# A change to a kernel

A Trainium2 kernel in Tile for eight cores. Each change is traced through the code before it is run; then its result is given, and at the end why.

## The inputs

From the reference program:

~~~python
D_MODEL = 1024
BATCH = 1
SEQ = 256
DEPTH = 2
HEAD_DIM = 64
H_A = 4
H_B = 4
H_C = 8
D_MIX = (H_A + H_B + H_C) * HEAD_DIM
IDX_HEADS = 8
IDX_DIM = 64
TOPK_MAX = 256
DILATIONS = ((128, 1), (512, 4), (2048, 16))
Q_BLOCK = 128
D_FF = 2816
N_MOD = 9
IN_COLS = 3 * D_MIX + IDX_HEADS * IDX_DIM + IDX_DIM + IDX_HEADS
EPS = 1e-6
kernel_name = 'hybrid_dsa_stickbreak_dilated_macaron_adaln'
_drawn_inputs = setup_float32
def setup_float32(seed: int = 0) -> dict:
    key = jax.random.key(0)
    ks = jax.random.split(key, 24)
    f32 = jnp.float32
    L, D = DEPTH, D_MODEL
    def nrm(k, shape, scale):
        return jax.random.normal(k, shape, f32) * scale
    def gain(k, shape):
        return 1.0 + 0.05 * jax.random.normal(k, shape, f32)
    return {
        'x': nrm(ks[0], (BATCH, SEQ, D), 1.0),
        'c': nrm(ks[1], (BATCH, D), 1.0),
        'w_ada': nrm(ks[2], (L, D, N_MOD * D), 0.5 * D ** -0.5),
        'b_ada': nrm(ks[3], (L, N_MOD * D), 0.02),
        'norm_ffn1': gain(ks[4], (L, D)),
        'w_gate1': nrm(ks[5], (L, D, D_FF), D ** -0.5),
        'w_up1': nrm(ks[6], (L, D, D_FF), D ** -0.5),
        'w_down1': nrm(ks[7], (L, D_FF, D), D_FF ** -0.5),
        'norm_mix': gain(ks[8], (L, D)),
        'w_in': nrm(ks[9], (L, D, IN_COLS), D ** -0.5),
        'qn_a': gain(ks[10], (L, HEAD_DIM)),
        'kn_a': gain(ks[11], (L, HEAD_DIM)),
        'qn_c': gain(ks[12], (L, HEAD_DIM)),
        'kn_c': gain(ks[13], (L, HEAD_DIM)),
        'g_out': gain(ks[14], (L, D_MIX)),
        'w_out': nrm(ks[15], (L, D_MIX, D), D_MIX ** -0.5),
        'norm_ffn2': gain(ks[16], (L, D)),
        'w_gate2': nrm(ks[17], (L, D, D_FF), D ** -0.5),
        'w_up2': nrm(ks[18], (L, D, D_FF), D ** -0.5),
        'w_down2': nrm(ks[19], (L, D_FF, D), D_FF ** -0.5),
    }
def setup_float32(seed=0):
    import zlib
    import numpy as np
    out = dict(_drawn_inputs(seed))
    spreads = {}
    factors = {'norm_ffn1': 3.479,
     'qn_a': 6.543,
     'kn_a': 7.548,
     'qn_c': 5.5,
     'kn_c': 6.939,
     'norm_ffn2': 4.286}
    for name, (base, spread) in spreads.items():
        noise = np.random.default_rng([zlib.crc32(name.encode()), seed]).standard_normal(out[name].shape)
        drawn = base * np.exp(spread * noise) if base else spread * noise
        out[name] = jnp.asarray(drawn.astype(out[name].dtype))
    for name, factor in factors.items():
        out[name] = (out[name] * factor).astype(out[name].dtype)
    return out
def setup_inputs():
    return {k: jnp.asarray(v).astype(jnp.bfloat16) for k, v in setup_float32(0).items()}
~~~

## The kernel

This version passes the check below. Parts that the changes do not touch are left out, as marked.

~~~python
import contextlib
import numpy as np
import concourse.bass as bass
from concourse import mybir
BF = mybir.dt.bfloat16
H16 = mybir.dt.float16
F32 = mybir.dt.float32
I32 = mybir.dt.int32
ALU = mybir.AluOpType
ACT = mybir.ActivationFunctionType
AX = mybir.AxisListType
GROUPS = [list(range(8))]
CORES = ("core_a", "core_b", "hbm")
NEG = -1.0e30
DEPTH = 4
EPS = 1e-6
MB = [(0, 128), (128, 128), (256, 96)]
def input_shard_spec():
    return {
        "x": (None, None, CORES),
        "c": (None, CORES),
        "w_ada": (None, CORES, None),
# ... lines 23 to 33 left out
def _consts():
# ... lines 35 to 37 left out
    T = np.arange(256)
# ... lines 39 to 49 left out
    def split(b):
        b = np.maximum(b, -60000.0)
        hi = b.astype(np.float16)
        return np.stack([hi, (b - hi.astype(np.float32)).astype(np.float16)], axis=-2)
    ba = np.zeros((8, 128, 256), np.float32)
    bc = np.zeros((8, 128, 384), np.float32)
    cnt = (dist <= 128) * 1 + (dist % 4 == 0) * 1 + (dist % 16 == 0) * 1
    cnt = np.where(causal, cnt, 0)
    lc = np.where(cnt > 0, np.log(np.maximum(cnt, 1)), NEG).astype(np.float32)
    for r in range(8):
# ... lines 60 to 62 left out
        full = np.where(cnt > 0, -sc[r] * dist, 0).astype(np.float32) + lc
        bc[r, :, 0:128] = full[0:128, 0:128]
        bc[r, :, 128:384] = full[128:256]
    c["biasa"] = split(ba)
    c["biasc"] = split(bc)
    mb = np.where(dist > 0, 0, -30000.0).astype(np.float16)[:, ::-1]
    c["maskb"] = np.ascontiguousarray(mb).reshape(2, 128, 256)
# ... lines 70 to 74 left out
def kernel(tc, ins, outs):
    ET = mybir.EngineType
    with tc.manual_schedule(engines={ET.PE, ET.DVE, ET.Activation, ET.SP}):
        _body(tc, ins, outs[0])
def _body(tc, ins, out):
    nc = tc.nc
    cn = {k: nc.inline_tensor(v, name="c_" + k) for k, v in _consts().items()}
    with contextlib.ExitStack() as es:
# ... lines 83 to 85 left out
        def mm_tile(shape, dt=F32, name="mm"):
            return ps.tile(shape, dt, name=name, tag="mm", bufs=6)
        def sm_tile(shape, dt=F32, name="sm"):
            return ps.tile(shape, dt, name=name, tag="sm", bufs=2)
        def tmp(shape, dt, name, bufs=1):
            return rot.tile(shape, dt, name=name, tag=name, bufs=bufs)
        def mm(*a, **k):
            return nc.tensor.matmul(*a, **k)
        SYNC = mybir.DependencyInfo(mybir.DependencyClass.Sync, mybir.DependencyReason.DATA)
        chain = []
        todo = []
        def start(dst, src, after=None):
            i = nc.sync.dma_start(out=dst, in_=src)
            if after is not None:
                tc.add_manual_dep(i.ins, after.ins.name, SYNC, reason="gate")
            if len(chain) >= DEPTH:
                tc.add_manual_dep(i.ins, chain[-DEPTH].ins.name, SYNC, reason="pace")
            chain.append(i)
        def dma(dst, src):
            todo.append((dst, src))
        def issue(n=None, after=None):
            n = len(todo) if n is None else n
            for dst, src in todo[:n]:
                start(dst, src, after)
            del todo[:n]
        rows = pool.tile([64, 128], BF, name="rows")
        nc.vector.memset(rows[:], 0.0)
        ada = {0: pool.tile([128, 9216], BF, name="ada0"), 1: None}
        def load_ada(l, m0, m1):
            dma(ada[l][:, m0 * 1024:m1 * 1024], ins["w_ada"][l][:, m0 * 1024:m1 * 1024])
        def load_const(name, shape, src, dt):
            t = pool.tile(shape, dt, name=name)
            dma(t[:], src)
            return t
        crow = pool.tile([1, 128], BF, name="crow")
        nc.sync.dma_start(out=crow[:], in_=ins["c"][:, :])
        scr = pool.tile([128, 1], F32, name="scr")
        scr2 = pool.tile([128, 1], F32, name="scr2")
        nc.vector.memset(scr[:], 1.0)
        one = pool.tile([1, 1], BF, name="one")
        nc.vector.memset(one[:], 1.0)
        def table(fn):
            nc.scalar.activation(scr2[:], scr[:], fn)
# ... lines 129 to 134 left out
        ident16 = pool.tile([128, 128], H16, name="ident16")
        identb = pool.tile([128, 128], BF, name="identb")
        identf = pool.tile([128, 128], F32, name="identf")
        nc.sync.dma_start(out=ident16[:], in_=cn["ident16"][:, :])
        x0 = pool.tile([128, 2, 128], BF, name="x0")
# ... lines 140 to 145 left out
        cond = pool.tile([128, 1], H16, name="cond")
        nc.scalar.activation(cond[:], pc_[:], ACT.Silu)
        nc.vector.tensor_copy(identb[:], ident16[:])
        def load_gu(l, i):
            r = []
            for n, nm in (("wg", "w_gate"), ("wu", "w_up")):
                t = pool.tile([128, 8, 352], BF, name=f"{n}{l}{i}", tag=n, bufs=2)
                s = ins[f"{nm}{i}"][l].rearrange("(j p) f -> p j f", p=128)
                for a in range(2):
                    dma(t[:, 4 * a:4 * a + 4], s[:, 4 * a:4 * a + 4])
                r.append(t)
            return r
        def load_down(l, i):
            d = pool.tile([128, 3, 1024], BF, name=f"wd{l}{i}", tag="wd", bufs=2)
            for b in range(2):
                dma(d[:, b, :], ins[f"w_down{i}"][l][b * 128:b * 128 + 128, :])
            dma(d[0:96, 2, :], ins[f"w_down{i}"][l][256:352, :])
            return d
        def alloc_in(l):
            return (pool.tile([128, 8, 648], BF, name=f"wi{l}"), pool.tile([128, 8, 512], BF, name=f"wh{l}"))
        def load_heads(l, cols):
            for dst, off, idx in cols:
                dma(win[l][1][:, :, dst:dst + 64], ins["w_in"][l][:, bass.ds(idx * 64 + off, 64)].rearrange("(j p) f -> p j f", p=128))
        def load_v(l):
            load_heads(l, ((256, 512, hd), (320, 1864, hd), (384, 3144, pid)))
        def load_in(l, part):
            w = ins["w_in"][l]
            ti, th = win[l]
            if part == 0:
                s = w[:, 768:1352].rearrange("(j p) f -> p j f", p=128)
                for a in range(4):
                    dma(ti[:, 2 * a:2 * a + 2, 0:512], s[:, 2 * a:2 * a + 2, 0:512])
                load_heads(l, ((448, 1352, hd),))
            else:
                dma(ti[:, :, 576:648], w[:, 1280:1352].rearrange("(j p) f -> p j f", p=128))
                dma(ti[:, :, 512:576], w[:, bass.ds(hd * 64 + 1608, 64)].rearrange("(j p) f -> p j f", p=128))
                load_heads(l, ((0, 0, hd), (64, 2120, pid), (128, 256, hd), (192, 2632, pid)))
        def load_out(l):
            t = pool.tile([128, 12, 128], BF, name=f"wo{l}")
            dma(t[0:64, 0:8], ins["w_out"][l][512:1024, :].rearrange("(k p) f -> p k f", p=64))
            dma(t[64:128, 0:8], ins["w_out"][l][0:512, :].rearrange("(k p) f -> p k f", p=64))
            dma(t[0:64, 8:12], ins["w_out"][l][0:256, :].rearrange("(k p) f -> p k f", p=64))
            return t
# ... lines 189 to 201 left out
        cst = pool.tile([128, 1], BF, name="cst")
        nc.vector.memset(cst[:], 1.0 / 1024)
        zlim = pool.tile([128, 2], F32, name="zlim")
        nc.vector.memset(zlim[:, 0:1], 640.0)
        nc.vector.memset(zlim[:, 1:2], 80.0)
        phalf = pool.tile([128, 8], F32, name="phalf")
        nc.vector.memset(phalf[:], -0.5)
        gsc = pool.tile([128, 3], F32, name="gsc")
        nc.vector.memset(gsc[:], 0.5)
        nc.vector.memset(gsc[:, 1:2], 1.0)
        cmean = pool.tile([128, 128], BF, name="cmean")
        nc.vector.memset(cmean[:], 1.0 / 128)
        wz = pool.tile([128, 512], H16, name="wz")
        nc.vector.memset(wz[:], 0.0)
        def warm(n):
            t = mm_tile([128, 512], name="warm")
            for i in range(n):
                mm(t[:], lhsT=ident16[:], rhs=wz[:], start=True, stop=True)
        def exchange(dst, src, stream, **kw):
            with tc.collective(replica_groups=GROUPS, shared_outs=[dst], sems=1, stream=stream) as cc:
                (recv,) = cc.sems
                inc = cc.remote_dma_broadcast_einops(dst, src, remote_sem=recv, **kw)
                cc.wait_inc(recv, inc, acquire=[dst])
        def gather(dst, src, stream):
            exchange(dst, src, stream, repeat="R p f -> S p R f")
        def a2a(dst, src, stream):
            exchange(dst, src, stream, rearrange="R p S f -> S p R f")
        md = {l: pool.tile([128, 9], F32, name=f"md{l}") for l in range(2)}
        gain = {l: pool.tile([128, 3], F32, name=f"gain{l}") for l in range(2)}
        gates = {l: pool.tile([128, 3], F32, name=f"gate{l}") for l in range(2)}
        mods_mm = []
        def mods_mms(l, ms, p, i0, i1):
            for i, m in enumerate(ms[i0:i1], i0):
                for b in range(8):
                    x = mm(p[:, i, b:b + 1], lhsT=ada[l][:, m * 1024 + b * 128:m * 1024 + b * 128 + 128], rhs=cond[:], start=True, stop=True)
            return x
        def mods_send(l, ms, name, p=None, i0=0):
            nm = len(ms)
            if p is None:
                p = sm_tile([128, nm, 8], name="pm" + name)
            mods_mm.append(mods_mms(l, ms, p, i0, nm))
            ms_ = pool.tile([128, 8, nm], F32, name="ms" + name)
            nc.scalar.copy(ms_[:], p[:].rearrange("p m b -> p b m"))
            mr = pool.tile([128, 8, nm], F32, name="mr" + name)
            a2a(mr[:], ms_[:], "M")
            return mr
        def mods_recv(l, mr, nm, name, spans):
            red = pool.tile([128, nm], F32, name="red" + name)
            first = nc.vector.tensor_reduce(out=red[:], in_=mr[:].rearrange("p r m -> p m r"), axis=AX.X, op=ALU.add)
            o = 0
            for a, b in spans:
                nc.vector.tensor_add(md[l][:, a:b], red[:, o:o + b - a], colt[:, l * 9 + a:l * 9 + b])
                o += b - a
            return first
        def gain_cols(l, s0, s1):
            nc.vector.scalar_tensor_tensor(out=gain[l][:, s0:s1], in0=md[l][:, 3 * s0 + 1:3 * s1 - 1:3], scalar=1.0,
                                           in1=colt[:, 18 + 2 * s0 + l:17 + 2 * s1 + l:2], op0=ALU.add, op1=ALU.mult)
        def gate_cols(l, s0, s1):
            nc.vector.tensor_mul(gates[l][:, s0:s1], md[l][:, 3 * s0 + 2:3 * s1:3], gsc[:, s0:s1])
        mra = mods_send(0, [0, 1], "a")
        issue(2, mods_mm[-1])
        PW = 132
        def col_pay():
            return tmp([128, PW], H16, "pay", 4)
        xT = [pool.tile([128, 128], F32, name=f"xT{h}") for h in range(2)]
# ... lines 267 to 271 left out
        colt = pool.tile([128, 32], F32, name="colt")
        sq0 = []
        for h in range(2):
            nc.vector.tensor_copy(xT[h][:], xp[:, h * 128:(h + 1) * 128])
            sq0.append(tmp([128, 128], BF, "sq", 2))
            nc.scalar.activation(sq0[h][:], xT[h][:], ACT.Square)
        nc.vector.tensor_copy(colt[:], rt[:])
        nc.vector.tensor_copy(identf[:], ident16[:])
        pay0 = [col_pay() for _ in range(2)]
        def x_pre(l, s):
            pay = col_pay()
            nc.gpsimd.tensor_copy(pay[:, 128:130], md[l][:, 3 * s:3 * s + 1].to_broadcast([128, 2]))
            return pay
        def x_first(l, s, h, pay):
            sq = tmp([128, 128], BF, "sq", 2)
            nc.scalar.activation(sq[:], xT[h][:], ACT.Square)
            nc.scalar.mul(pay[:, 0:128], xT[h][:], gain[l][:, s:s + 1])
            return pay, sq
        def x_send(ctx, h, rcv):
            pay, sq = ctx
            st = sm_tile([128, 1], name="st")
            mm(st[:], lhsT=sq[:], rhs=cst[:], start=True, stop=True)
            x = nc.vector.tensor_scalar(out=pay[:, 130:132].bitcast(F32), in0=st[:], scalar1=EPS / 8, scalar2=None, op0=ALU.add)
            gather(rcv[:, h].bitcast(I32), pay[:].bitcast(I32), "AB"[h])
            return x
        sh = {}
        def shift_cols(l):
            p = pool.tile([128, 2], H16, name=f"shp{l}")
            nc.vector.tensor_copy(p[:], md[l][:, 3:4].to_broadcast([128, 2]))
            sh[l] = pool.tile([128, 8, 2], H16, name=f"sh{l}")
            gather(sh[l][:].bitcast(I32), p[:].bitcast(I32), "M")
        def new_rcv(l, s):
            return pool.tile([128, 2, 8, PW], H16, name=f"rcv{l}{s}", tag=f"rcv{s}")
        def residual(p, l, s, h):
            nc.vector.scalar_tensor_tensor(out=xT[h][:], in0=p, scalar=gates[l][:, s:s + 1], in1=xT[h][:], op0=ALU.mult, op1=ALU.add)
        def ffn(l, i, s, rcv, nxt, prev, loads=(0, 0, 0, 0, 0), hook=None):
# ... lines 308 to 311 left out
            def r_first(h):
                ms = tmp([128, 1], F32, "msf", 2)
                nc.vector.tensor_reduce(out=ms[:], in_=rcv[:, h, :, 130:132].bitcast(F32).rearrange("p k c -> p c k"), axis=AX.X, op=ALU.add)
                rc = tmp([128, 1], F32, "rcf", 2)
                nc.gpsimd.tensor_tensor(out=rc[:], in0=ms[:], in1=phalf[:, 0:1], op=ALU.pow)
                return rc
            P, T, SG, BC = {}, {}, {}, {}
            def gu_mm(h, b, q):
                o, n = MB[b]
                m = 128 if h else 129
                P[h, b, q] = mm_tile([128, m], name="pgu")
                w = (wg, wu)[q]
                xs = [mm(P[h, b, q][0:n, :], lhsT=w[:, j, o:o + n], rhs=rcv[:, h, j, 0:m], start=(j == 0), stop=(j == 7)) for j in range(8)]
                return xs[0]
            def rbcast(h, rc):
                rp = sm_tile([128, 128], name="rp")
                mm(rp[:], lhsT=rc[:].to_broadcast([128, 128]), rhs=identf[:], start=True, stop=True)
                rb[h] = tmp([128, 128], F32, "rbf", 2)
                nc.scalar.copy(rb[h][:], rp[:])
            def g_evac(h, b):
                n = MB[b][1]
                p = P[h, b, 0]
                T[h, b] = t1 = tmp([128, 2, 128], F32, "t1", 3)
                SG[h, b] = sg = tmp([128, 128], F32, "sg", 3)
                if h == 0:
                    BC[b] = tmp([128, 2], F32, "bcol", 4)
                    nc.vector.tensor_copy(BC[b][0:n, 0:1], p[0:n, 128:129])
                nc.vector.tensor_mul(t1[0:n, 0, :], p[0:n, 0:128], rb[h][0:n, :])
                nc.scalar.activation(sg[0:n, :], t1[0:n, 0, :], ACT.Silu, bias=BC[b][0:n, 0:1])
            def u_evac(h, b):
                n = MB[b][1]
                p = P[h, b, 1]
                nc.vector.tensor_mul(T[h, b][0:n, 1, :], p[0:n, 0:128], rb[h][0:n, :])
                if h == 0:
                    nc.vector.tensor_copy(BC[b][0:n, 1:2], p[0:n, 128:129])
            def hidden(h, b):
                n = MB[b][1]
                nc.vector.scalar_tensor_tensor(out=hid[h][0:n, b, :], in0=T[h, b][0:n, 1, :], scalar=BC[b][0:n, 1:2],
                                               in1=SG[h, b][0:n, :], op0=ALU.add, op1=ALU.mult)
            def down(h):
                snd = tmp([128, 8, 128], H16, "snd", 2)
                p = [mm_tile([128, 2, 128], name="pd") for _ in range(4)]
                for b, (o, n) in enumerate(MB):
                    for r in range(8):
                        mm(p[r // 2][:, r % 2, :], lhsT=d[0:n, b, r * 128:(r + 1) * 128], rhs=hid[h][0:n, b, :],
                           start=(b == 0 and r % 2 == 0), stop=(b == 2), skip_group_check=True)
                for r in range(4):
                    x = (nc.scalar.copy if r % 2 else nc.vector.tensor_copy)(snd[:, 2 * r:2 * r + 2, :], p[r][:])
                issue(loads[2 + 2 * h], x)
                rs = pool.tile([128, 8, 128], H16, name=f"rs{l}{i}{h}", tag=f"rs{i}{h}")
                a2a(rs[:], snd[:], "AB"[h])
                return rs
            def finish(h, rs):
                if nxt is None:
                    def last():
                        po = mm_tile([128, 128], name="po")
                        mm(po[:], lhsT=xT[h][:], rhs=identf[:], start=True, stop=False)
                        for k in range(8):
                            mm(po[:], lhsT=rs[:, k, :], rhs=dgate[:], start=False, stop=(k == 7))
                        xo = tmp([128, 128], BF, "xo", 2)
                        nc.vector.tensor_copy(xo[:], po[:])
                        gather(fin[:, h], xo[:], "AB"[h])
                        nc.sync.dma_start(out=out[0, h * 128:(h + 1) * 128, :], in_=fin[:, h].rearrange("p r f -> p (r f)"))
                    return last, lambda: None
                nl, ns, nr = nxt
                box = []
                def a():
                    acc = mm_tile([128, 128], name="acc")
                    for k in range(8):
                        mm(acc[:], lhsT=ident16[:], rhs=rs[:, k, :], start=(k == 0), stop=(k == 7))
                    pay = x_pre(nl, ns)
                    residual(acc[:], l, s, h)
                    box.append(x_first(nl, ns, h, pay))
                def b():
                    return x_send(box[0], h, nr)
                return a, b
            rc = r_first(0)
            issue(loads[0], gu_mm(0, 0, 0))
            gu_mm(0, 0, 1)
            gu_mm(0, 1, 0)
            rbcast(0, rc)
            g_evac(0, 0)
            u_evac(0, 0)
            prev[0]()
            gu_mm(0, 2, 0)
            g_evac(0, 1)
            hidden(0, 0)
            gu_mm(0, 1, 1)
            issue(loads[1], prev[1]())
            u_evac(0, 1)
            g_evac(0, 2)
            hidden(0, 1)
            gu_mm(0, 2, 1)
            u_evac(0, 2)
            hidden(0, 2)
            if nxt is None:
                dgate = tmp([128, 128], H16, "dgate")
                nc.vector.tensor_scalar(out=dgate[:], in0=ident16[:], scalar1=gates[l][:, s:s + 1], scalar2=None, op0=ALU.mult)
            fA = finish(0, down(0))
            rc = r_first(1)
            post = hook() if hook else None
            gu_mm(1, 0, 0)
            gu_mm(1, 0, 1)
            gu_mm(1, 1, 0)
            rbcast(1, rc)
            if post:
                post()
            g_evac(1, 0)
            u_evac(1, 0)
            g_evac(1, 1)
            gu_mm(1, 2, 0)
            hidden(1, 0)
            fA[0]()
            gu_mm(1, 1, 1)
            u_evac(1, 1)
            g_evac(1, 2)
            hidden(1, 1)
            gu_mm(1, 2, 1)
            u_evac(1, 2)
            issue(loads[3], fA[1]())
            hidden(1, 2)
            end = finish(1, down(1))
            if i == 1:
                nc.scalar.preload_act_table_set("natural_log_exp_and_others")
            return end
        def diag(dst, n, col):
            nc.vector.tensor_scalar(out=dst, in0=ident16[0:n, 0:n], scalar1=col, scalar2=None, op0=ALU.mult)
        def rsqrt(dst, src, n):
            t = tmp([128, n], F32, "ln", 2)
            nc.scalar.activation(t[:], src, ACT.Ln)
            nc.scalar.activation(dst, t[:], ACT.Exp, scale=-0.5)
        def mix(l, rm, nxt, prev, loads, hook, hook2):
            ti, th = win[l]
            rm_st = rm[:, :, :, 130:132].bitcast(F32)
            ms, rc = [None, None], [None, None]
            rib = tmp([128, 256], H16, "rib")
            rbq = tmp([128, 256], F32, "rbq")
            msr = tmp([128, 256], BF, "msr")
            qsl = bass.ds(hf * 128, 128)
            hs = (slice(0, 128), slice(128, 256))
            def own(j):
                return rm[:, bass.ds(hf, 1), j, 0:128].rearrange("p o t -> p (o t)")
            def stats(h):
                ms[h] = tmp([128, 1], F32, "ms", 2)
                nc.vector.tensor_reduce(out=ms[h][:], in_=rm_st[:, h].rearrange("p k c -> p c k"), axis=AX.X, op=ALU.add)
            def spread(h):
                rp = sm_tile([128, 128], name="rp2")
                mm(rp[:], lhsT=ms[h][:].to_broadcast([128, 128]), rhs=identf[:], start=True, stop=True)
                ln = tmp([128, 128], F32, "lnm", 2)
                nc.scalar.activation(ln[:], rp[:], ACT.Ln)
                nc.scalar.activation(rib[:, hs[h]], ln[:], ACT.Exp, scale=0.5)
                nc.scalar.activation(rbq[:, hs[h]], ln[:], ACT.Exp, scale=-0.5)
                nc.scalar.mul(msr[:, hs[h]], rp[:], EPS)
            def col_rc(h):
                rc[h] = tmp([128, 1], F32, "rc", 2)
                rsqrt(rc[h][:], ms[h][:], 1)
            def proj_kk(h, n):
                p = mm_tile([128, n], name="pkk")
                for j in range(8):
                    x = mm(p[:], lhsT=ti[:, j, 512:640], rhs=rm[:, h, j, 0:n], start=(j == 0), stop=False, skip_group_check=True)
                    if h == 1 and j == 0:
                        issue(loads[1], x)
                return p
            def proj_qk(h, n):
                p = mm_tile([128, 2, n], name="pqk")
                for q in range(2):
                    for j in range(8):
                        mm(p[:, q, :], lhsT=th[:, j, q * 128:q * 128 + 128], rhs=rm[:, h, j, 0:n],
                           start=(q == 0 and j == 0), stop=False, skip_group_check=True)
                return p
            def proj_v(h):
                for j in range(8):
                    mm(pv[:, h, :], lhsT=rm[:, h, j, 0:128], rhs=th[:, j, 256:448], start=(h == 0 and j == 0), stop=False, skip_group_check=True)
                rank1(pv[:, h, :], rib[0:1, hs[h]], br[:, 0:192])
            def rank1(dst, lhsT, rhs):
                mm(dst, lhsT=lhsT, rhs=rhs, start=False, stop=True, skip_group_check=True)
            KK = tmp([128, 256], H16, "KK")
            ki2 = tmp([128, 256], H16, "ki2")
            QK = tmp([128, 2, 256], H16, "QK")
            Q1, K1 = QK[:, 0, :], QK[:, 1, :]
            V = tmp([128, 2, 192], H16, "V")
            def evac_kk(h, p):
                nc.vector.tensor_mul(KK[:, hs[h]], p[:, 0:128], rbq[:, hs[h]])
                nc.vector.tensor_mul(ki2[0:64, hs[h]], p[64:128, 0:128], rbq[64:128, hs[h]])
            def evac_v(h):
                nc.scalar.mul(V[:, h, :], pv[:, h, :], rc[h][:])
            def norm_sq(p):
                sqk = tmp([128, 2, 128], BF, "sqk", 2)
                nc.scalar.activation(sqk[:], p[:, :, 0:128], ACT.Square)
                return sqk
            def norm_rs(h, sqk):
                pn = sm_tile([128, 2, 128], name="pn")
                mm(pn[:], lhsT=blk[:], rhs=sqk[:], start=True, stop=False, skip_group_check=True)
                for q in range(2):
                    mm(pn[:, q, :], lhsT=cmean[:], rhs=msr[:, hs[h]], start=False, stop=True, skip_group_check=True)
                nb = tmp([128, 2, 128], F32, "nb", 2)
                nc.scalar.activation(nb[:], pn[:], ACT.Ln)
                nc.scalar.activation(nb[:], nb[:], ACT.Exp, scale=-0.5)
                return nb
            def norm_mul(h, p, nb):
                nc.vector.scalar_tensor_tensor(out=QK[:, 0, hs[h]], in0=p[:, 0, 0:128], scalar=gam[:, l:l + 1], in1=nb[:, 0, :], op0=ALU.mult, op1=ALU.mult)
                nc.vector.tensor_mul(QK[:, 1, hs[h]], p[:, 1, 0:128], nb[:, 1, :])
            kA = proj_kk(0, 129)
            stats(0)
            bc = tmp([128, 3], F32, "bck")
            nc.scalar.copy(bc[:, 0:1], kA[:, 128:129])
            spread(0)
            qA = proj_qk(0, 129)
            nc.scalar.copy(bc[:, 1:3], qA[:, :, 128])
            bd = tmp([128, 3, 128], H16, "bdk")
            for i in range(3):
                diag(bd[:, i, :], 128, bc[:, i:i + 1])
            QI = [(ti, b * 128, 128) for b in range(4)] + [(th, 448, 64)]
            bci = tmp([128, 5], F32, "bci")
            def shift_qi(i0, i1):
                pb = mm_tile([128, 5], name="pb")
                for i in range(i0, i1):
                    w, o, n = QI[i]
                    for j in range(8):
                        mm(pb[0:n, i:i + 1], lhsT=w[:, j, o:o + n], rhs=sh[l][:, j, 0:1], start=(i == i0 and j == 0), stop=(j == 7), skip_group_check=True)
                m = min(i1, 4)
                nc.scalar.copy(bci[:, i0:m], pb[:, i0:m])
                if i1 == 5:
                    nc.scalar.copy(bci[0:64, 4:5], pb[0:64, 4:5])
            prev[0]()
            rank1(kA[:, 0:128], bd[:, 0, :], rib[:, hs[0]])
            for q in range(2):
                rank1(qA[:, q, 0:128], bd[:, 1 + q, :], rib[:, hs[0]])
            warm(2)
            issue(loads[0], prev[1]())
            sqA = norm_sq(qA)
            shift_qi(0, 2)
            nbA = norm_rs(0, sqA)
            shift_qi(2, 5)
            evac_kk(0, kA)
            br = tmp([1, 200], H16, "brow")
            def row(w, o, n, d):
                pbr = mm_tile([1, n], name="pbr")
                for j in range(8):
                    mm(pbr[:], lhsT=sh[l][:, j, 0:1], rhs=w[:, j, o:o + n], start=(j == 0), stop=(j == 7))
                nc.scalar.copy(br[:, d:d + n], pbr[:])
            row(ti, 640, 8, 192)
            col_rc(0)
            if l:
                warm(1)
            stats(1)
            norm_mul(0, qA, nbA)
            kB = proj_kk(1, 128)
            bi = tmp([128, 5, 128], H16, "bdi")
            for i, (w, o, n) in enumerate(QI):
                diag(bi[0:n, i, 0:n], n, bci[0:n, i:i + 1])
            pqi = [mm_tile([128, 2, 128], name="pqi") for _ in range(2)]
            def proj_qi(b):
                for j in range(8):
                    mm(pqi[b // 2][:, b % 2, :], lhsT=ti[:, j, b * 128:b * 128 + 128], rhs=own(j), start=(b % 2 == 0 and j == 0), stop=False, skip_group_check=True)
            def bias_qi(b):
                rank1(pqi[b // 2][:, b % 2, :], bi[:, b, :], rib[:, qsl])
            spread(1)
            proj_qi(0)
            proj_qi(1)
            pwi = sm_tile([128, 8], name="pwi")
            for j in range(8):
                mm(pwi[:], lhsT=own(j), rhs=ti[:, j, 640:648], start=(j == 0), stop=False)
            mm(pwi[:], lhsT=rib[0:1, qsl], rhs=br[:, 192:200], start=False, stop=True)
            rank1(kB[:], bd[:, 0, :], rib[:, hs[1]])
            bias_qi(0)
            bias_qi(1)
            wsel = tmp([128, 8], F32, "wsel")
            nc.vector.tensor_copy(wsel[:], pwi[:])
            wdg = tmp([128, 8, 128], H16, "wdg")
            def wdiag(hh, eng):
                for h in hh:
                    eng.tensor_scalar(out=wdg[:, h, :], in0=ident16[:], scalar1=wsel[:, h:h + 1], scalar2=None, op0=ALU.mult)
            wdiag((5, 7), nc.gpsimd)
            wdiag((0, 2), nc.vector)
            evac_kk(1, kB)
            qi = tmp([128, 4, 128], H16, "qi")
            nc.scalar.copy(qi[:, 0:2], pqi[0][:])
            proj_qi(2)
            proj_qi(3)
            bias_qi(2)
            bias_qi(3)
            nc.scalar.copy(qi[:, 2:4], pqi[1][:])
            wdiag((1, 3, 4, 6), nc.vector)
            rl = tmp([128, 8, 256], H16, "rl")
            for gp in range(2):
                pr = [mm_tile([128, 2, 256], name="pr") for _ in range(2)]
                for g in range(2):
                    for q in range(2):
                        ksrc = (ki2 if q == 0 else KK)[64 * q:64 * q + 64, :]
                        mm(pr[q][:, g, :], lhsT=qi[64 * q:64 * q + 64, 2 * gp + g, :], rhs=ksrc, start=True, stop=True)
                nc.vector.tensor_scalar(out=rl[:, 4 * gp:4 * gp + 3:2, :], in0=pr[0][:], scalar1=0.0, scalar2=None, op0=ALU.max)
# ... lines 604 to 607 left out
            S = tmp([128, 256], F32, "S")
            nc.vector.tensor_add(S[:], psc[:], idxmask[:])
            qB = proj_qk(1, 128)
            for q in range(2):
                rank1(qB[:, q, :], bd[:, 1 + q, :], rib[:, hs[1]])
            sqB = norm_sq(qB)
            pqb = sm_tile([128, 128], name="pqb")
            for j in range(8):
                mm(pqb[0:64, :], lhsT=th[:, j, 448:512], rhs=own(j), start=(j == 0), stop=False)
            mm(pqb[0:64, :], lhsT=bi[0:64, 4, 0:64], rhs=rib[0:64, qsl], start=False, stop=True)
            row(th, 256, 192, 0)
            qbr = tmp([128, 128], F32, "qbr")
            nc.scalar.copy(qbr[0:64, :], pqb[0:64, :])
            qb = tmp([128, 128], H16, "qb")
            nc.gpsimd.tensor_tensor(out=qb[0:64, :], in0=qbr[0:64, :], in1=rbq[0:64, qsl], op=ALU.mult)
            def topk():
                wk = S
                for it in range(8):
                    m8 = tmp([128, 8], F32, "m8", 2)
                    nc.vector.max(out=m8[:], in_=wk[:])
                    yield m8
                    if it < 7:
                        nwk = tmp([128, 256], F32, "wk", 2)
                        nc.vector.match_replace(out=nwk[:], in_to_replace=m8[:], in_values=wk[:], imm_value=-3.0e38)
                        wk = nwk
                        yield None
            tk = topk()
            def step(n):
                r = None
                for _ in range(n):
                    r = next(tk)
                return r
            nbB = norm_rs(1, sqB)
            step(5)
            norm_mul(1, qB, nbB)
            pl = mm_tile([128, 384], name="pl")
            for i in range(2):
                mm(pl[:], lhsT=ident16[:], rhs=biasc[:, i, :], start=(i == 0), stop=False, skip_group_check=True)
            pa = mm_tile([128, 256], name="pa")
            for i in range(2):
                mm(pa[:], lhsT=ident16[:], rhs=biasa[:, i, :], start=(i == 0), stop=False, skip_group_check=True)
            pz = mm_tile([128, 256], name="pz")
            mm(pz[:], lhsT=ident16[:], rhs=maskb[:], start=True, stop=False)
            mm(pz[:], lhsT=qb[0:64, :], rhs=KK[0:64, ::-1], start=False, stop=True)
# ... lines 652 to 659 left out
            mm(pa[:], lhsT=Q1[0:64, qsl], rhs=K1[0:64, :], start=False, stop=True, skip_group_check=True)
            pv = mm_tile([128, 2, 192], name="pv")
            proj_v(0)
            proj_v(1)
# ... lines 664 to 670 left out
            QB = ((0, 128), (128, 256))
# ... lines 672 to 686 left out
            for q in range(2):
                diag(dg[:, q, :], 128, rls[:, q:q + 1])
            post = hook() if hook else warm(2)
            pay = tmp([128, 264], H16, "payo")
            nc.gpsimd.memset(pay[64:128, 128:256], 0.0)
            sqo = tmp([128, 64], F32, "sqo", 2)
            sto = tmp([128, 4], F32, "sto")
            pbt = mm_tile([128, 2, 128], H16, name="pbt")
            for b in range(2):
                nc.tensor.transpose(pbt[:, b, :], ab[:, b * 128:(b + 1) * 128], ident16[:])
            warm(2)
            ptb = tmp([128, 2, 128], H16, "ptb")
            nc.scalar.copy(ptb[:], pbt[:])
            pob = mm_tile([128, 192], name="pob")
            for b in range(2):
                mm(pob[64:128, 0:128], lhsT=V[:, b, 64:128], rhs=ptb[:, b, :], start=(b == 0), stop=(b == 1))
# ... lines 703 to 706 left out
            nc.scalar.activation(sqo[:], pobq[:], ACT.Square, scale=1.0 / 16, accum_out=sto[:, 2:3])
            pct = mm_tile([128, 3, 128], name="pct")
            mm(pct[:, 0, :], lhsT=pc[:, 0:128], rhs=dg[:, 0, :], start=True, stop=True)
            for b in range(2):
                mm(pct[:, 1 + b, :], lhsT=pc[:, 128 + b * 128:256 + b * 128], rhs=dg[:, 1, :], start=True, stop=True)
            warm(2)
            ptc = tmp([128, 3, 128], H16, "ptc")
            nc.scalar.copy(ptc[:], pct[:])
            poc = mm_tile([64, 256], name="poc")
            mm(poc[:, 0:128], lhsT=V[:, 0, 128:192], rhs=ptc[:, 0, :], start=True, stop=True)
            for b in range(2):
# ... lines 718 to 720 left out
            for b in range(2):
                mm(pocq[:, 1, :], lhsT=ptc[:, 1 + b, :], rhs=V[:, b, 128:192], start=(b == 0), stop=(b == 1))
            warm(4)
            nc.scalar.mul(pay[0:64, 0:256], poc[:], gcol[0:64, l:l + 1])
            sb2 = tmp([128, 2], F32, "sb2")
# ... lines 726 to 732 left out
            cqs = tmp([128, 2, 64], H16, "cqs")
            nc.scalar.copy(cqs[:], pocq[:])
            sqc = tmp([128, 64], F32, "sqc", 2)
            for h in range(2):
                nc.vector.tensor_tensor_reduce(out=sqc[:], in0=pocq[:, h, :], in1=cqs[:, h, :], scale=1.0 / 512, scalar=EPS / 8,
                                               op0=ALU.mult, op1=ALU.add, accum_out=pay[:, 256 + 2 * h:258 + 2 * h].bitcast(F32))
            oc = pool.tile([128, 8, 264], H16, name=f"oc{l}", tag="oc")
# ... lines 740 to 742 left out
            nc.vector.reciprocal(rls[:, 2:3], lsum[:, 2:3])
            pat = [mm_tile([128, 128], H16, name="pat") for _ in range(2)]
            for b in range(2):
                nc.tensor.transpose(pat[b][:], pac[:, b * 128:(b + 1) * 128], ident16[:])
# ... lines 747 to 750 left out
            nc.vector.tensor_copy(pta[0][:], pat[0][:])
            nc.scalar.copy(pta[1][:], pat[1][:])
            nc.vector.tensor_scalar(out=rls[:, 3:4], in0=rls[:, 2:3], scalar1=1.0 / 16, scalar2=None, op0=ALU.mult)
            rlbs = tmp([128, 64], F32, "rlbs")
            nc.scalar.copy(rlbs[:], rlb[:])
            poaq = sm_tile([128, 64], name="poaq")
            for b in range(2):
                mm(poaq[:], lhsT=pta[b][:], rhs=V[:, b, 0:64], start=(b == 0), stop=(b == 1))
            poa = mm_tile([128, 64], name="poa")
            for t in range(2):
                for b in range(2):
                    mm(poa[64 * t:64 * t + 64, :], lhsT=V[:, b, 0:64], rhs=pta[b][:, 64 * t:64 * t + 64], start=(b == 0), stop=(b == 1))
            pay2 = tmp([128, 68], H16, "pay2")
            nc.scalar.activation(sqo[:], poaq[:], ACT.Square, scale=rls[:, 3:4], accum_out=sto[:, 3:4])
            nc.vector.scalar_tensor_tensor(out=pay2[:, 0:64], in0=poa[:], scalar=gcol[:, 2 + l:3 + l], in1=rlbs[:], op0=ALU.mult, op1=ALU.mult)
            x = nc.vector.scalar_tensor_tensor(out=pay2[:, 64:68].bitcast(F32), in0=sto[:, 3:4].to_broadcast([128, 2]), scalar=EPS / 4,
                                           in1=hmask[:], op0=ALU.add, op1=ALU.mult)
            od = pool.tile([128, 8, 68], H16, name=f"od{l}", tag="od")
            gather(od[:].bitcast(I32), pay2[:].bitcast(I32), "B")
            issue(loads[2], x)
            warm(4)
            if post:
                post()
            so = tmp([128, 6], F32, "so")
            ro = tmp([128, 6], F32, "ro")
            y3 = [tmp([128, 3, 128], H16, "y3", 2) for _ in range(2)]
            pyc = [mm_tile([128, 128], name="pyc") for _ in range(2)]
            pyb = [mm_tile([128, 128], name="pyb") for _ in range(2)]
            pya = [mm_tile([128, 128], name="pya") for _ in range(2)]
            nc.vector.tensor_reduce(out=so[:, 0:4], in_=oc[:, :, 256:264].bitcast(F32).rearrange("p k c -> p c k"), axis=AX.X, op=ALU.add)
            rsqrt(ro[:, 0:4], so[:, 0:4], 4)
            def heads_cb(h):
                for k in range(8):
                    mm(pyc[h][:], lhsT=oc[0:64, k, hs[h]], rhs=wo[l][0:64, k, :], start=(k == 0), stop=(k == 7))
                    if k % 2 == 0:
                        mm(pyb[h][:], lhsT=oc[64:128, k + h, 0:128], rhs=wo[l][64:128, 4 + k // 2, :], start=(k == 0), stop=(k == 6))
            def heads_a(h):
                for kk in range(4):
                    for t in range(2):
                        w = wo[l][0:64, 8 + kk, :] if t == 0 else wo[l][64:128, kk, :]
                        x = mm(pya[h][64 * t:64 * t + 64, :], lhsT=od[64 * t:64 * t + 64, 2 * kk + h, 0:64], rhs=w, start=(kk == 0), stop=(kk == 3))
                return x
            pyt = [None, None]
            def join(h, gs):
                for g in gs:
                    mm(pyt[h][:], lhsT=y3[h][:, g, :], rhs=ident16[:], start=(g == 0), stop=(g == 2))
            def scale_c(h):
                nc.scalar.mul(y3[h][:, 0, :], pyc[h][:], ro[:, h:h + 1])
            def scale_b(h):
                nc.vector.tensor_scalar(out=y3[h][:, 1, :], in0=pyb[h][:], scalar1=ro[:, 2 + h:3 + h], scalar2=None, op0=ALU.mult)
            heads_cb(0)
            heads_cb(1)
            scale_b(0)
            scale_c(0)
            nc.vector.tensor_reduce(out=so[:, 4:6], in_=od[:, :, 64:68].bitcast(F32).rearrange("p k c -> p c k"), axis=AX.X, op=ALU.add)
            rsqrt(ro[:, 4:6], so[:, 4:6], 2)
            scale_b(1)
            scale_c(1)
            heads_a(0)
            heads_a(1)
            pays = [x_pre(nxt[0], nxt[1]) for _ in range(2)]
            nc.vector.tensor_scalar(out=y3[0][:, 2, :], in0=pya[0][:], scalar1=ro[:, 4:5], scalar2=None, op0=ALU.mult)
            nc.scalar.mul(y3[1][:, 2, :], pya[1][:], ro[:, 5:6])
            for h in range(2):
                pyt[h] = sm_tile([128, 128], name="pyt")
                join(h, (0, 1, 2))
            for h in range(2):
                residual(pyt[h][:], l, 1, h)
            ctx = [x_first(nxt[0], nxt[1], h, pays[h]) for h in range(2)]
            for h in range(2):
                x_send(ctx[h], h, nxt[2])
            table(ACT.Silu)
            if hook2:
                hook2()
                warm(1)
            else:
                warm(4)
        mods_recv(0, mra, 2, "a", ((0, 2),))
        gain_cols(0, 0, 1)
        rcv = new_rcv(0, 0)
        for h in range(2):
            nc.vector.tensor_scalar(out=pay0[h][:, 0:128], in0=xT[h][:], scalar1=gain[0][:, 0:1], scalar2=None, op0=ALU.mult)
            x = nc.vector.tensor_copy(pay0[h][:, 128:130], md[0][:, 0:1].to_broadcast([128, 2]))
            x = x_send((pay0[h], sq0[h]), h, rcv)
        issue(6, x)
        warm(6)
        fin = pool.tile([128, 2, 8, 128], BF, name="fin")
        nop = (lambda: None, lambda: None)
        gcol = pool.tile([128, 4], F32, name="gcol")
        gam = pool.tile([128, 2], F32, name="gam")
        for dst, off, idx in ((0, 512, pid), (64, 256, hd)):
            nc.scalar.dma_start(out=rows[32:34, dst:dst + 64], in_=ins["g_out"][:, bass.ds(idx * 64 + off, 64)])
        for dst in (0, 64):
            nc.scalar.dma_start(out=rows[34:36, dst:dst + 64], in_=ins["g_out"][:, bass.ds(hd * 64, 64)])
        for i, n in enumerate(("qn_a", "qn_c", "kn_a", "kn_c")):
            c0 = 64 * (i % 2)
            nc.scalar.dma_start(out=rows[36 + 2 * (i // 2):38 + 2 * (i // 2), c0:c0 + 64], in_=ins[n][:, :])
        def hook0():
            mrb = mods_send(0, [2, 3, 4], "b")
            rt2 = sm_tile([128, 32], BF, name="rt2")
            nc.tensor.transpose(rt2[:], rows[32:64, :], identb[32:64, 32:64])
            def post():
                nc.vector.tensor_copy(gcol[:], rt2[:, 0:4])
                colt2 = tmp([128, 4], F32, "colt2")
                nc.vector.tensor_copy(colt2[:], rt2[:, 4:8])
                nc.vector.scalar_tensor_tensor(out=gam[:], in0=colt2[:, 0:2], scalar=0.125, in1=colt2[:, 2:4], op0=ALU.mult, op1=ALU.mult)
                mods_recv(0, mrb, 3, "b", ((2, 5),))
                shift_cols(0)
                gain_cols(0, 1, 2)
                gate_cols(0, 0, 1)
            return post
        def hook0b():
            mrd = mods_send(0, [5, 6, 7, 8], "d")
            def post():
                mods_recv(0, mrd, 4, "d", ((5, 9),))
                gain_cols(0, 2, 3)
                gate_cols(0, 1, 3)
            return post
        mrc = []
        def hook1a():
            mrc.append(mods_send(1, range(9), "c"))
        def hook1():
            mods_recv(1, mrc[0], 9, "c", ((0, 9),))
            shift_cols(1)
            gain_cols(1, 0, 3)
            gate_cols(1, 0, 3)
        end = nop
        for l in range(2):
            rm = new_rcv(l, 1)
            end = ffn(l, 1, 0, rcv, (l, 1, rm), end, (0, 0, 7, 0, 3) if l == 0 else (3, 2, 3, 1, 0), hook0 if l == 0 else None)
            if l == 0:
                load_ada(0, 5, 7)
                hmask = load_const("hmask", [128, 2], cn["hmask"][bass.ds(pid, 1)].rearrange("o p f -> (o p) f"), F32)
                idxmask = load_const("idxmask", [128, 256], cn["idxmask"][bass.ds(hf, 1)].rearrange("o p f -> (o p) f"), F32)
                load_ada(0, 7, 9)
                maskb = load_const("maskb", [128, 256], cn["maskb"][bass.ds(hf, 1)].rearrange("o p f -> (o p) f"), H16)
                biasc = load_const("biasc", [128, 2, 384], cn["biasc"][bass.ds(pid, 1)].rearrange("o p s f -> (o p) s f"), H16)
                biasa = load_const("biasa", [128, 2, 256], cn["biasa"][bass.ds(pid, 1)].rearrange("o p s f -> (o p) s f"), H16)
                ada[1] = pool.tile([128, 9216], BF, name="ada1")
                for m in range(0, 9, 2):
                    load_ada(1, m, min(m + 2, 9))
                wo[0] = load_out(0)
                gu[0, 2] = load_gu(0, 2)
                n1 = len(todo) - 12
                wd[0, 2] = load_down(0, 2)
                gu[1, 1] = load_gu(1, 1)
                wd[1, 1] = load_down(1, 1)
                win[1] = alloc_in(1)
                load_in(1, 1)
                load_in(1, 0)
                load_v(1)
                wo[1] = load_out(1)
            else:
                gu[1, 2] = load_gu(1, 2)
                wd[1, 2] = load_down(1, 2)
                n1 = None
            rcv2 = new_rcv(l, 2)
            mix(l, rm, (l, 2, rcv2), end, (10, n1, 5) if l == 0 else (0, None, 0), hook0b if l == 0 else None, hook1a if l == 0 else None)
            if l == 0:
                rcv = new_rcv(1, 0)
                end = ffn(0, 2, 2, rcv2, (1, 0, rcv), nop, (3, 1, 4, 1, 0), hook1)
            else:
                end = ffn(1, 2, 2, rcv2, None, nop)
                end[0]()
~~~

## The check

Each version is built for the chip and then run in the instruction-level simulator with its race detector on. The run must end, and the outputs must be finite and agree with the reference within bounds. A version can fail by a data race, a semaphore race, a deadlock, NaN or inf, wrong values, a read of memory that it has not written, or a refusal by the build. The simulator fills memory that was never written with NaN and refuses most reads of bytes that still belong to an earlier tile. Tile gives a tile its slot at its first write; tiles of one tag take their slots in the order in which the code first writes them, while other ready work may be reordered; a deadlock over slots is found when the kernel is built.

## Change 1, to the kernel above

~~~diff
--- before.py
+++ after.py
@@ -816,13 +816,14 @@
                 join(h, (0, 1, 2))
             for h in range(2):
                 residual(pyt[h][:], l, 1, h)
+            if hook2:
+                hook2[0]()
             ctx = [x_first(nxt[0], nxt[1], h, pays[h]) for h in range(2)]
             for h in range(2):
                 x_send(ctx[h], h, nxt[2])
             table(ACT.Silu)
             if hook2:
-                hook2()
-                warm(1)
+                hook2[1]()
             else:
                 warm(4)
         mods_recv(0, mra, 2, "a", ((0, 2),))
@@ -867,8 +868,12 @@
                 gate_cols(0, 1, 3)
             return post
         mrc = []
+        pmc = []
         def hook1a():
-            mrc.append(mods_send(1, range(9), "c"))
+            pmc.append(mm_tile([128, 9, 8], name="pmc"))
+            mods_mms(1, range(9), pmc[0], 0, 5)
+        def hook1b():
+            mrc.append(mods_send(1, range(9), "c", pmc[0], 5))
         def hook1():
             mods_recv(1, mrc[0], 9, "c", ((0, 9),))
             shift_cols(1)
@@ -905,7 +910,7 @@
                 wd[1, 2] = load_down(1, 2)
                 n1 = None
             rcv2 = new_rcv(l, 2)
-            mix(l, rm, (l, 2, rcv2), end, (10, n1, 5) if l == 0 else (0, None, 0), hook0b if l == 0 else None, hook1a if l == 0 else None)
+            mix(l, rm, (l, 2, rcv2), end, (10, n1, 4) if l == 0 else (0, None, 0), hook0b if l == 0 else None, (hook1a, hook1b) if l == 0 else None)
             if l == 0:
                 rcv = new_rcv(1, 0)
                 end = ffn(0, 2, 2, rcv2, (1, 0, rcv), nop, (3, 1, 4, 1, 0), hook1)
~~~

### Trace

1. The diff in order.
 - `mix`: `hook2[0]()` now runs between `residual` and `x_first`; `hook2[1]()` runs after `table(ACT.Silu)`; the old `warm(1)` goes.
 - `hook1a` takes a PSUM tile `pmc` [128, 9, 8] F32 of tag "mm" (6 slots) and runs `mods_mms` for i = 0..4. `hook1b` runs `mods_send` with i0 = 5. Previously the tile was tag "sm".
 - The `mix` call for l = 0: loads `(10, n1, 5)` becomes `(10, n1, 4)`, and the hook becomes a pair. This moves the position in the `todo` list.

2. Does the split matmul cover all columns once? `enumerate(ms[i0:i1], i0)` with `range(9)` gives i = 0..4 and m = 0..4 first, then `ms[5:9]` with i = 5..8. Each i writes 8 columns, b = 0..7, so 40 plus 32 gives 72 columns, all of `[128, 9, 8]`. `nm = len(ms)` is 9, so `ms_` and `mr` keep their shapes. Every column is written before `nc.scalar.copy(ms_[:], p[:]...)`.

3. Is PSUM legal here? `pmc` is 9*8*4 = 288 B, inside a 2 KiB bank. Each matmul has `start=True, stop=True`. The Trainium skill's PSUM page states that such a start clears written-bits over the bank, not data, and nothing accumulates in this tile, so columns 0..39 survive the second batch. Tag "mm": the last six tiles written before it are `pyc`, `pyb`, `pya`, two each. Their readers are `scale_c`, `scale_b` and the two writes of `y3[h][:, 2, :]`, all written ahead of `hook2[0]()`. A slot therefore comes free without waiting on anything behind the new matmuls. The next "mm" tiles are `pgu` in `ffn`, after the copy that frees `pmc`. No slot cycle appears.

4. Are the operands ready at the earlier place? `cond` is written at the start. `ada[1]` columns come from five transfers queued by `load_ada(1, ...)`. Let T be `len(todo)` just after `load_gu(0, 2)`; `n1 = T - 12`. The last entries of those T are `load_out(0)` (3) and `load_gu(0, 2)` (4), so the `ada1` entries end at T-7. In `mix(0)` the first two issues send 10 + T - 12 = T - 2. All of `ada[1]` is sent at `proj_kk(1, 128)`, before `hook1a`. This place holds.

5. Neighbours: on PE the 40 matmuls stand between `join` and the `st` matmuls; on ACT the copy follows `table(ACT.Silu)` as it did. `warm(1)` only wrote a scratch bank. `hook1` still reads `mrc[0]`, appended by `hook1b` before `ffn(0, 2, ...)`. No needed wait left with the removed line.

6. Now the smaller load count. Entries after T, in order:
 - `load_down(0, 2)`: T+1..T+3
 - `load_gu(1, 1)`: T+4..T+7
 - `load_down(1, 1)`: T+8..T+10
 - `load_in(1, 1)`: 1 + 1 + 4, T+11..T+16
 - `load_in(1, 0)`: four `a` pieces T+17..T+20, then `load_heads(l, ((448, 1352, hd),))` at T+21
 - `load_v(1)`: T+22..T+24; `load_out(1)`: T+25..T+27

 Before the change, `mix(0)` ended at T-2+5 = T+3. Now it ends at T-2+4 = T+2. Later counts are unchanged, so each later point up to the start of `mix(1)` is one entry behind.

7. Does `ffn(0, 2)` still find its weights? It starts at T+2; the third piece of `wd[0, 2]` is T+3. `issue(loads[0], ...)` sends 3, reaching T+5, ahead of `down(0)`. Then 1, 4, 1 and 0 give T+6, T+10, T+11, T+11. `gu[1, 1]` and `wd[1, 1]` are complete at T+10, before `ffn(1, 1)`. These weights are safe.

8. Does `mix(1)` find its weights? `ffn(1, 1)` has loads `(3, 2, 3, 1, 0)`, a sum of 9: T+11+9 = T+20. In the old version this was T+21, exactly through the end of `load_in(1, 0)`. Now T+21, the only writer of `win[1][1][:, :, 448:512]`, is still in `todo` when `mix(1)` begins.

9. When is T+21 sent, and when are its bytes read? `mix(1)` has loads `(0, None, 0)`. `issue(loads[0], prev[1]())` sends none, since 0 is not None. The rest goes out at `issue(loads[1], x)` inside `proj_kk(1, 128)`. Before that, `shift_qi(2, 5)` runs i = 2, 3, 4; for i = 4, `QI[4]` is `(th, 448, 64)`, so `lhsT=w[:, j, o:o + n]` is `th[:, j, 448:512]` for j = 0..7. That read is in program order ahead of the transfer. Dependency tracking then makes the transfer wait for the read; it cannot turn the order round.

10. Could something else have filled these bytes? `alloc_in(1)` makes `wh1` under its own name, and the other `load_heads` destinations on it are 0, 64, 128, 192, then 256, 320, 384, each 64 wide, ending at 448. None touches 448..511. The left-out lines do not obviously send transfers in between; the old totals landing exactly on T+21 agree with none doing so. The bytes are unwritten, so NaN fill goes to `pb[0:64, 4:5]`, then `bci`, `bi[:, 4]`, `pqb`, `qb` and `pz`.

11. The riskiest-looking part, the split of `pmc`, closes. The lasting fault is the count 5 to 4: on every schedule, `shift_qi(2, 5)` in the second layer reads 64 weight columns before any write to them. The forecast is a read of never-written memory, with NaN downstream as its consequence.

Verdict before the run: it reads memory that it has not written, or goes out of bounds (chance of passing: 3 in 100).

### Result

The version read memory that it had not written, or went out of bounds.

~~~text
concourse.bass_interp.WorkerFailure: Worker process crashed during simulation: 1 (exit code 1), 2 (exit code 1), 3 (exit code 1), 4 (exit code 1), 5 (exit code 1), 6 (exit code 1), 7 (exit code 1), 8 (exit code 1)
Worker 1 raised RuntimeError: Attempt to read data for sbuf tensor wh1_609 (id: 99) accessed memory that's uninitialized
(The other workers' errors are in this exception's `raised`, and on stderr.)
~~~

## Trying a fix

Steps 8 and 9 found this fault: `wh1_609` in the message is `win[1][1]`, read at columns 448 to 511 before T+21. A repair can send one more entry before `mix(1)`; adding it in `ffn(0, 2)` keeps the new 4 and restores every later position.

~~~diff
--- before.py
+++ after.py
@@ -914,5 +914,5 @@
             if l == 0:
                 rcv = new_rcv(1, 0)
-                end = ffn(0, 2, 2, rcv2, (1, 0, rcv), nop, (3, 1, 4, 1, 0), hook1)
+                end = ffn(0, 2, 2, rcv2, (1, 0, rcv), nop, (4, 1, 4, 1, 0), hook1)
             else:
                 end = ffn(1, 2, 2, rcv2, None, nop)
~~~

From T+2 the first issue of `ffn(0, 2)` now reaches T+6, as in the passing kernel, and `ffn(1, 1)` ends at T+21, so the weight columns are written before `shift_qi` reads them. Only T+3 moves later, and it still precedes `down(0)`. The weight slots it opens follow finished first-FFN uses. The remaining risk is a second fault in the split of `pmc`, which the early crash could hide; its slot and column counts close. Chance of passing: 93 in 100.

The patched version passed the check.

The pass confirms that one more entry sent before `mix(1)` closes the fault, and that nothing behind the refused read fails; the patched version was not run on a chip. It cures, because the load is now issued before the read. It keeps the split and the 4, and gives up nothing of the change. By the same count, the 5 in `mix(0)` or one more in the counts of `ffn(1, 1)` should also do. No run tested the split alone.

## Why change 1 failed

The rule, from the code and the runs: the load of the bytes that a read needs must stand ahead of that read in program order, since dependency tracking keeps that order and does not reverse it. `issue` sends only from the front of `todo`, so the running total of the counts decides. The 5 of `mix(0)` protected these columns with no entry to spare. The message names the tensor and not the columns; the columns follow from the count, and the patch, which puts T+21 back ahead of `mix(1)`, agrees. On a chip the code's order also puts the matmul before the transfer, so it would multiply by whatever SBUF held.

The trace in hindsight. The forecast was right. Steps 6 to 9 decided it, and their totals recount correctly. Step 10 partly rested on left-out lines ("do not obviously send transfers in between"); the refused read settles that nothing had sent the entry earlier. Its chain of NaN into `pz` was not run, since the simulator stopped at the read. The `pmc` split, closed in steps 2 to 5, runs in `mix(0)`, and `shift_qi(2, 5)` in `mix(1)` reads `sh[1]`, which comes from it through `hook1`; so it ran ahead of the refused read. The patched version keeps the split unchanged and passes, which bears those steps out.

To carry over. When a change alters a count that releases transfers from a queue, carry the running total to the end of the program and compare it with the entry that each later first read needs.
